# A change to a kernel

A Trainium2 kernel in Tile for eight cores. Each change is traced through the code before it is run; then its result is given, and at the end why.

## The inputs

From the reference program:

~~~python
D_MODEL = 1024
BATCH = 1
SEQ = 512
DEPTH = 2
GRID_W = 64
ROPE_THETA = 10000.0
ATTN_HEADS = 8
ATTN_KV_HEADS = 2
ATTN_HEAD_DIM = 64
ATTN_WIDTH = ATTN_HEADS * ATTN_HEAD_DIM
KV_WIDTH = ATTN_KV_HEADS * ATTN_HEAD_DIM
Q_BLOCK = 128
CONV_CH = D_MODEL - ATTN_WIDTH
CONV_WIDTH = 31
CONV_PAD = CONV_WIDTH // 2
L0_IN = ATTN_WIDTH + 2 * KV_WIDTH + 2 * CONV_CH
RET_HEADS = 4
RET_KEY_DIM = D_MODEL // RET_HEADS
RET_VAL_DIM = 2 * RET_KEY_DIM
RET_QK_WIDTH = RET_HEADS * RET_KEY_DIM
RET_V_WIDTH = RET_HEADS * RET_VAL_DIM
L1_IN = 2 * RET_QK_WIDTH + 2 * RET_V_WIDTH
RET_CHUNK = 128
FFN_HIDDEN = -(-8 * D_MODEL // (3 * 256)) * 256
DEEPNORM_ALPHA = (2 * DEPTH) ** 0.25
DEEPNORM_BETA = (8 * DEPTH) ** -0.25
LN_EPS = 1e-5
RMS_EPS = 1e-6
kernel_name = 'hybrid_attn_conv_retention_encoder'
~~~

The reference program's inputs, by name, type and shape, before any split over the cores:

~~~text
x: bfloat16 [1, 512, 1024]
l0_w_in: bfloat16 [1024, 1792]
l0_q_norm_g: bfloat16 [64]
l0_k_norm_g: bfloat16 [64]
l0_dw_w: bfloat16 [31, 512]
l0_dw_b: bfloat16 [512]
l0_conv_norm_g: bfloat16 [512]
l0_conv_norm_b: bfloat16 [512]
l0_w_out: bfloat16 [1024, 1024]
l0_ln_mix_g: bfloat16 [1024]
l0_ln_mix_b: bfloat16 [1024]
l0_ffn_w_gate: bfloat16 [1024, 2816]
l0_ffn_w_up: bfloat16 [1024, 2816]
l0_ffn_w_down: bfloat16 [2816, 1024]
l0_ln_ffn_g: bfloat16 [1024]
l0_ln_ffn_b: bfloat16 [1024]
l1_w_in: bfloat16 [1024, 6144]
l1_log_decay_fwd: bfloat16 [4]
l1_log_decay_bwd: bfloat16 [4]
l1_ret_norm_g: bfloat16 [2048]
l1_w_out: bfloat16 [2048, 1024]
l1_ln_mix_g: bfloat16 [1024]
l1_ln_mix_b: bfloat16 [1024]
l1_ffn_w_gate: bfloat16 [1024, 2816]
l1_ffn_w_up: bfloat16 [1024, 2816]
l1_ffn_w_down: bfloat16 [2816, 1024]
l1_ln_ffn_g: bfloat16 [1024]
l1_ln_ffn_b: bfloat16 [1024]
~~~

## The kernel

This version passes the check below.

~~~python
import numpy as np
import ml_dtypes
from concourse import bass, mybir
F32 = mybir.dt.float32
BF = mybir.dt.bfloat16
I32 = mybir.dt.int32
ACT = mybir.ActivationFunctionType
OP = mybir.AluOpType
AX = mybir.AxisListType
A8 = ("core_a", "core_b", "hbm")
G8 = [list(range(8))]
P = 128
ALPHA = 4.0 ** 0.25
LN_EPS = 1e-5
RMS_EPS = 1e-6
def input_shard_spec():
    col = (None, A8)
    row = (A8, None)
    return {
        "l0_ffn_w_gate": col, "l0_ffn_w_up": col, "l0_ffn_w_down": row,
        "l1_ffn_w_gate": col, "l1_ffn_w_up": col, "l1_ffn_w_down": row,
        "l0_dw_w": col, "l0_dw_b": (A8,),
        "l1_ret_norm_g": (A8,),
        "l1_log_decay_fwd": (("core_a", "core_b"),),
        "l1_log_decay_bwd": (("core_a", "core_b"),),
    }
def _angles(head_dim):
    t = np.arange(512)
    axis_dim = head_dim // 2
    inv = 10000.0 ** (-np.arange(0, axis_dim, 2, dtype=np.float64) / axis_dim)
    ang = np.concatenate([(t // 64)[:, None] * inv, (t % 64)[:, None] * inv], axis=-1)
    return ang.T
def kernel(tc, ins, outs):
    nc = tc.nc
    E = mybir.EngineType
    bf = lambda a: np.ascontiguousarray(a).astype(ml_dtypes.bfloat16)
    ang0 = _angles(64).T.reshape(4, 128, 32).transpose(1, 0, 2)
    tab0 = np.stack([np.cos(ang0), np.sin(ang0)], axis=2).astype(np.float32)
    ang1 = _angles(256)
    rope1 = np.stack([np.cos(ang1), np.sin(ang1)], axis=1)
    cmask = np.zeros((128, 64))
    cmask[np.arange(128), np.arange(128) % 64] = 0.5
    cst_d = nc.inline_tensor(bf(np.concatenate([np.eye(128), cmask], axis=1)), name="kconst_bf")
    tab0_d = nc.inline_tensor(np.ascontiguousarray(tab0), name="kconst_r0")
    rope1_d = nc.inline_tensor(bf(rope1), name="kconst_r1")
    x = ins["x"]
    w_in0 = ins["l0_w_in"]
    w_in1 = ins["l1_w_in"]
    kp = "(k p) f -> p k f"
    one = lambda v: v.rearrange("(o f) -> o f", o=1)
    import contextlib
    with contextlib.ExitStack() as st:
        sp = st.enter_context(tc.sbuf_pool(name="acts", bufs=1))
        tp = st.enter_context(tc.sbuf_pool(name="tmp", bufs=2))
        ps = st.enter_context(tc.psum_pool(name="ps", bufs=5))
        ph = st.enter_context(tc.psum_pool(name="ph", bufs=1))
        pss = st.enter_context(tc.psum_pool(name="pss", bufs=2))
        V = nc.vector
        S = nc.scalar
        G = nc.gpsimd
        mixA = sp.tile([64, 8, 64], BF, name="mixA")
        mixC = sp.tile([P, 8, 32], BF, name="mixC")
        ag1 = [sp.tile([P, 8, 8, w], BF, name=f"ag1_{i}") for i, w in enumerate((16, 16, 32))]
        ag2 = [sp.tile([P, 8, 8, w], BF, name=f"ag2_{i}") for i, w in enumerate((16, 16, 32))]
        ag3 = [sp.tile([P, 8, 8, w], BF, name=f"ag3_{i}") for i, w in enumerate((16, 16, 32))]
        rs0 = [sp.tile([P, 8, 256], BF, name=f"rs0_{h}") for h in range(2)]
        rs1 = [sp.tile([P, 8, n], BF, name=f"rs1_{i}") for i, n in enumerate((256, 128, 128))]
        gR = [sp.tile([P, 8, 2, 32], BF, name=f"gR_{h}") for h in range(2)]
        yR = [sp.tile([P, 8, 2, 32], BF, name=f"yR_{h}") for h in range(2)]
        fin = [sp.tile([n, 8, 256], BF, name=f"fin_{i}") for i, n in enumerate((128, 64, 64))]
        xh = [[sp.tile([P, 8, 16], BF, name=f"xh{l}_{i}") for i in range(2)] for l in range(3)]
        q0, q1 = slice(0, 16), slice(16, 32)
        shared = [mixA, mixC, *ag1, *ag2, *ag3, *rs0, *rs1, *gR, *yR, *fin]
        sched = st.enter_context(tc.manual_schedule(engines={E.PE, E.Activation, E.DVE, E.Pool, E.SP}))
        cc = st.enter_context(tc.collective(replica_groups=G8, shared_outs=[b[:] for b in shared], sems=len(shared)))
        semof = {id(b): s for b, s in zip(shared, cc.sems)}
        def send(dst, src_ap, pat, gather):
            kw = {"repeat": pat} if gather else {"rearrange": pat}
            s = semof[id(dst)]
            inc = cc.remote_dma_broadcast_einops(dst[:], src_ap, remote_sem=s, **kw)
            cc.wait_inc(s, inc, acquire=[dst[:]])
        last = [None]
        def mm(out, lhsT, rhs, start, stop):
            last[0] = nc.tensor.matmul(out, lhsT, rhs, start=start, stop=stop)
        def tr(out, in_, idn, **kw):
            last[0] = nc.tensor.transpose(out, in_, idn, **kw)
        DEP = mybir.DependencyInfo(mybir.DependencyClass.Sync, mybir.DependencyReason.DATA)
        bulk = []
        def pump(n=1):
            for _ in range(min(n, len(bulk))):
                d = bulk.pop(0)()
                if last[0] is not None:
                    tc.add_manual_dep(d.ins, last[0].ins.name, DEP, reason="bulk pacing")
        l0cm = tc.sbuf_pool(name="l0", bufs=1)
        l0 = l0cm.__enter__()
        cst = sp.tile([P, 192], BF, name="cst")
        ident = cst[:, 0:128]
        cmaskt = cst[:, 128:192]
        xs = l0.tile([P, 4, 1024], BF, name="xs")
        xo = l0.tile([64, 1024], BF, name="xo")
        wqkv = l0.tile([P, 8, 192], BF, name="wqkv")
        wag = l0.tile([P, 8, 128], BF, name="wag")
        tab0s = l0.tile([P, 4, 2, 32], F32, name="tab0s")
        r1 = sp.tile([P, 2, 512], BF, name="r1")
        vrE = l0.tile([17, 128], BF, name="vrE")
        vrL = sp.tile([82, 128], BF, name="vrL")
        gr = l0.tile([1, 128], BF, name="gr")
        lg = sp.tile([1, 2], BF, name="lg")
        wo0 = l0.tile([P, 8, 1024], BF, name="wo0")
        wz = sp.tile([P, 512], BF, name="wz")
        V.memset(wz[:], 0.0)
        V.memset(vrE[:], 0.0)
        V.memset(vrL[:], 0.0)
        for t in range(4):
            nc.sync.dma_start(out=xs[:, t, :], in_=x[0, t * 128:(t + 1) * 128, :])
        S.dma_start(out=cst[:], in_=cst_d[:, :])
        S.dma_start(out=lg[0:1, 0:1], in_=one(ins["l1_log_decay_fwd"][:]))
        S.dma_start(out=lg[0:1, 1:2], in_=one(ins["l1_log_decay_bwd"][:]))
        pid = nc.sync.partition_id()
        q_ = nc.sync
        q_.dma_start(out=wag[:, :, 0:64], in_=w_in0[:, bass.ds(pid * 64 + 768, 64)].rearrange(kp, p=P))
        q_.dma_start(out=wag[:, :, 64:128], in_=w_in0[:, bass.ds(pid * 64 + 1280, 64)].rearrange(kp, p=P))
        q_.dma_start(out=wqkv[:, :, 0:64], in_=w_in0[:, bass.ds(pid * 64, 64)].rearrange(kp, p=P))
        q_.dma_start(out=wqkv[:, :, 64:128], in_=w_in0[:, bass.ds((pid // 4) * 64 + 512, 64)].rearrange(kp, p=P))
        q_.dma_start(out=wqkv[:, :, 128:192], in_=w_in0[:, bass.ds((pid // 4) * 64 + 640, 64)].rearrange(kp, p=P))
        q_.dma_start(out=tab0s[:], in_=tab0_d[:, :, :, :])
        q_.dma_start(out=xo[0:32, :], in_=x[0, bass.ds(pid * 32, 32), :])
        q_.dma_start(out=xo[32:64, :], in_=x[0, bass.ds(pid * 32 + 256, 32), :])
        wo = ins["l0_w_out"]
        def load_wo0(a, b):
            for u in range(a, b):
                j, b_ = u // 2, 1 - u % 2
                q_.dma_start(out=wo0[b_ * 64:b_ * 64 + 64, 2 * j:2 * j + 2, :],
                             in_=wo[b_ * 512 + j * 128:b_ * 512 + (j + 1) * 128, :].rearrange("(r p) d -> p r d", p=64))
        load_wo0(0, 6)
        for i, n in enumerate(("l0_ln_mix_g", "l0_ln_mix_b", "l0_ln_ffn_g", "l0_ln_ffn_b",
                               "l1_ln_mix_g", "l1_ln_mix_b", "l1_ln_ffn_g", "l1_ln_ffn_b")):
            q_.dma_start(out=vrL[8 * i:8 * i + 8, :], in_=ins[n].rearrange("(a b) -> a b", b=128))
        for a in (0, 64):
            q_.dma_start(out=vrL[64:72, a:a + 64], in_=ins["l0_conv_norm_g"].rearrange("(a b) -> a b", b=64))
            q_.dma_start(out=vrL[72:80, a:a + 64], in_=ins["l0_conv_norm_b"].rearrange("(a b) -> a b", b=64))
        q_.dma_start(out=vrL[80:82, :], in_=ins["l1_ret_norm_g"].rearrange("(a b) -> a b", b=128))
        load_wo0(6, 8)
        ones = sp.tile([P, 256], BF, name="ones")
        conesd = ones[:, 0:128]
        conesv = ones[:, 128:256]
        crow = sp.tile([1, 3, 128], BF, name="crow")
        V.memset(crow[:, 0, :], 1.0)
        V.memset(crow[:, 1, :], 0.375)
        V.memset(crow[:, 2, :], 3.0)
        V.memset(ones[:, 0:128], 1.0 / 1024)
        V.memset(ones[:, 128:256], 1.0 / 512)
        cones2 = l0.tile([P, 128], BF, name="cones2")
        V.memset(cones2[:], 0.0)
        for a in (0, 64):
            V.memset(cones2[a:a + 64, a:a + 64], 1.0 / 512)
        zz = l0.tile([P, 544], BF, name="zz")
        V.memset(zz[:], 0.0)
        G.dma_start(out=gr[:, 0:64], in_=one(ins["l0_q_norm_g"][:]))
        G.dma_start(out=gr[:, 64:128], in_=one(ins["l0_k_norm_g"][:]))
        G.dma_start(out=vrE[0:15, :], in_=ins["l0_dw_w"][0:30, :].rearrange("(i s) c -> i (s c)", s=2))
        G.dma_start(out=vrE[15:16, 0:64], in_=ins["l0_dw_w"][30:31, :])
        for a in (0, 64):
            G.dma_start(out=vrE[16:17, a:a + 64], in_=one(ins["l0_dw_b"][:]))
        def B(out, in_):
            bulk.append(lambda: q_.dma_start(out=out, in_=in_))
        MW = (128, 128, 96)
        def plan_ffn(l):
            wg = sp.tile([P, 8, 352], BF, name="wg", tag="wg")
            wu = sp.tile([P, 8, 352], BF, name="wu", tag="wu")
            wd = sp.tile([P, 3, 1024], BF, name="wd", tag="wd")
            for k in (0, 4):
                for t, n in ((wg, "gate"), (wu, "up")):
                    B(t[:, k:k + 4, :], ins[f"l{l}_ffn_w_{n}"][k * 128:(k + 4) * 128, :].rearrange(kp, p=P))
            d = ins[f"l{l}_ffn_w_down"]
            B(wd[:, 0, :], d[0:128, :])
            B(wd[:, 1, :], d[128:256, :])
            B(wd[0:96, 2, :], d[256:352, :])
            return wg, wu, wd
        def newton(v, n, p0=0, p1=P, fill=()):
            fill = list(fill)
            f = lambda: fill.pop(0)() if fill else None
            mk = lambda nm: tp.tile([P, n], F32, name=nm, tag=f"{nm}{n}")[p0:p1]
            y, e, p, o = mk("nwy"), mk("nwe"), mk("nwp"), mk("nwo")
            V.tensor_scalar(out=y.bitcast(I32), in0=v.bitcast(I32), scalar1=-0.5, scalar2=float(0x5F3759DF),
                            op0=OP.mult, op1=OP.add)
            f()
            V.tensor_tensor(out=e, in0=y, in1=y, op=OP.mult)
            f()
            V.tensor_tensor(out=e, in0=e, in1=v, op=OP.mult)
            f()
            V.scalar_tensor_tensor(out=p, in0=e, scalar=-10.0 / 3.0, in1=e, op0=OP.add, op1=OP.mult)
            f()
            V.scalar_tensor_tensor(out=o, in0=p, scalar=5.0, in1=y, op0=OP.add, op1=OP.mult)
            while fill:
                f()
            return o
        vt = sp.tile([P, 82], F32, name="vt")
        vE = sp.tile([P, 17], F32, name="vE")
        def gc(i, n=32):
            return vt[:, i:i + 8].unsqueeze(2).to_broadcast([P, 8, n])
        vbox = []
        def prep_late():
            pv = pss.tile([P, 82], BF, name="pv", tag="st")
            tr(pv[:], vrL[:], ident[0:82, 0:82])
            vbox.append(pv[:])
        def vt_scale():
            gv = vt[:, 0:64].rearrange("p (l b c) -> p l b c", b=2, c=8)[:, :, 0, :]
            G.tensor_scalar(out=gv, in0=gv, scalar1=0.375, scalar2=None, op0=OP.mult)
            G.tensor_scalar(out=vt[:, 80:82], in0=vt[:, 80:82], scalar1=0.375, scalar2=None, op0=OP.mult)
        def warm(n, pool=pss, tag="st"):
            jk = pool.tile([P, 512], F32, name="jk", tag=tag)
            for _ in range(n):
                nc.tensor.matmul(jk[:], wz[:, 0:128], wz[:], start=True, stop=True)
        tw = l0.tile([1, 2], F32, name="tw")
        S.activation(out=tw[:], in_=crow[:, 0, 0:2], func=ACT.Exp)
        grb = l0.tile([P, 2, 2, 32], F32, name="grb")
        grn = l0.tile([P, 2, 32], F32, name="grn")
        Ct = l0.tile([P, 4, 2, 2, 32], F32, name="Ct")
        Sn = l0.tile([P, 4, 2, 2, 32], F32, name="Sn")
        diag = l0.tile([P, 16, 64], BF, name="diag")
        lgb = l0.tile([P, 2], F32, name="lgb")
        Dt = sp.tile([P, 896], BF, name="Dt")
        dl = l0.tile([P, 896], F32, name="dl")
        dn = l0.tile([P, 896], F32, name="dn")
        idA = sp.tile([P, 2, 128], BF, name="idA")
        xT = l0.tile([P, 8, 512], BF, name="xT")
        def x_tile(t, cp):
            pt = ps.tile([P, 8, 128], BF, name="pt", tag="mm")
            for k in range(8):
                tr(pt[:, k, :], xs[:, t, k * 128:(k + 1) * 128], ident)
            cp(xT[:, :, t * 128:(t + 1) * 128], pt[:])
        G.iota(dl[:], [[1, 896]], base=-384, channel_multiplier=-1, allow_small_or_imprecise_dtypes=True)
        warm(6)
        x_tile(0, V.tensor_copy)
        a_hi = float(np.float32(ALPHA).astype(ml_dtypes.bfloat16))
        V.tensor_scalar(out=idA[:, 0, :], in0=ident, scalar1=a_hi, scalar2=None, op0=OP.mult)
        V.tensor_scalar(out=idA[:, 1, :], in0=ident, scalar1=ALPHA - a_hi, scalar2=None, op0=OP.mult)
        x_tile(1, S.copy)
        pl = pss.tile([P, 2], F32, name="pl", tag="st")
        mm(pl[:], crow[:, 0, :], lg[:], True, True)
        warm(2)
        x_tile(2, V.tensor_copy)
        S.copy(lgb[:], pl[:])
        x_tile(3, V.tensor_copy)
        V.tensor_scalar(out=dn[:], in0=dl[:], scalar1=0.0, scalar2=lgb[:, 1:2], op0=OP.min, op1=OP.mult)
        V.tensor_scalar(out=dl[:], in0=dl[:], scalar1=0.0, scalar2=lgb[:, 0:1], op0=OP.max, op1=OP.mult)
        V.tensor_tensor(out=dl[:], in0=dl[:], in1=dn[:], op=OP.subtract)
        pgr = pss.tile([P, 128], F32, name="pgr", tag="st")
        mm(pgr[:, 0:64], crow[:, 1, :], gr[:, 0:64], True, True)
        mm(pgr[:, 64:128], crow[:, 2, :], gr[:, 64:128], True, True)
        S.copy(grb[:].rearrange("p g h d -> p (g h d)"), pgr[:])
        S.mul(grn[:], pgr[:].rearrange("p (g h d) -> p g h d", g=2, h=2)[:, :, 1, :], -1.0)
        pE = pss.tile([P, 17], BF, name="pE", tag="st")
        tr(pE[:], vrE[:], ident[0:17, 0:17])
        S.copy(vE[:], pE[:])
        G.tensor_tensor(out=diag[:], in0=cmaskt.unsqueeze(1).to_broadcast([P, 16, 64]),
                        in1=vE[:, 0:16].unsqueeze(2).to_broadcast([P, 16, 64]), op=OP.mult)
        tb = lambda i: tab0s[:, :, i, :].unsqueeze(2).to_broadcast([P, 4, 2, 32])
        gb = lambda ap: ap.unsqueeze(1).to_broadcast([P, 4, 2, 32])
        G.tensor_tensor(out=Sn[:, :, :, 0, :], in0=tb(1), in1=gb(grn[:]), op=OP.mult)
        G.tensor_tensor(out=Sn[:, :, :, 1, :], in0=tb(1), in1=gb(grb[:, :, 0, :]), op=OP.mult)
        G.tensor_tensor(out=Ct[:, :, :, 0, :], in0=tb(0), in1=gb(grb[:, :, 0, :]), op=OP.mult)
        G.tensor_tensor(out=Ct[:, :, :, 1, :], in0=tb(0), in1=gb(grb[:, :, 1, :]), op=OP.mult)
        pag = ps.tile([P, 512], F32, name="pag", tag="mm")
        for k in range(8):
            mm(pag[:], wag[:, k, :], xT[:, k, :], k == 0, k == 7)
        th = l0.tile([64, 512], F32, name="th")
        S.activation(out=th[:], in_=pag[64:128], func=ACT.Tanh, scale=0.5)
        S.activation(out=Dt[:], in_=dl[:], func=ACT.Exp)
        V.scalar_tensor_tensor(out=zz[0:64, 15:527], in0=th[:], scalar=1.0, in1=pag[0:64], op0=OP.add, op1=OP.mult)
        V.tensor_copy(zz[64:128, 14:526], zz[0:64, 15:527])
        qkT = l0.tile([64, 2, 512], BF, name="qkT")
        v0 = l0.tile([P, 4, 64], BF, name="v0")
        pq = []
        for h in range(2):
            pq_ = ps.tile([P, 2, 192], F32, name="pq", tag="mm")
            pq.append(pq_)
            for t in range(2):
                for k in range(8):
                    mm(pq_[:, t, :], xT[:, k, (2 * h + t) * 128:(2 * h + t + 1) * 128], wqkv[:, k, :], k == 0, k == 7)
        pcv = ps.tile([P, 256], F32, name="pcv", tag="mm")
        def conv(a, b):
            for u in range(a, b):
                i, h = divmod(u, 2)
                last[0] = nc.tensor.matmul(pcv[64 * h:64 * h + 64, :], diag[:, i, :], zz[:, 2 * i + 256 * h:2 * i + 256 * h + 256],
                                           start=i == 0, stop=i == 15, tile_position=(0, 64 * h))
        qkb = []
        v_ = l0.tile([P, 8], F32, name="v_")
        sqs = [l0.tile([P, 2, 128], F32, name=f"sqs{h}") for h in range(2)]
        pqs = [l0.tile([P, 2, 192], F32, name=f"pqs{h}") for h in range(2)]
        for h in range(2):
            S.copy(pqs[h][:], pq[h][:])
            S.activation(out=sqs[h][:], in_=pqs[h][:, :, 0:128], func=ACT.Square)
        rbox = [{}, {}]
        def rope_ops(h):
            pv4 = pqs[h][:, :, 0:128].rearrange("p t (g a d) -> p t g a d", g=2, a=2)
            t1 = l0.tile([P, 2, 2, 2, 32], F32, name="t1", tag="t1", bufs=2)
            t2 = l0.tile([P, 2, 2, 2, 32], F32, name="t2", tag="t2", bufs=2)
            f3 = lambda ap: ap.rearrange("p t g a d -> p t (g a d)")
            rbox[h]["t1"] = t1
            def prod():
                V.tensor_tensor(out=f3(t1[:]), in0=pqs[h][:, :, 0:128], in1=f3(Ct[:, 2 * h:2 * h + 2]), op=OP.mult)
            def half(a):
                return lambda: (V if h == 0 else G).tensor_tensor(out=t2[:, :, :, a, :], in0=pv4[:, :, :, 1 - a, :],
                                               in1=Sn[:, 2 * h:2 * h + 2, :, a, :], op=OP.mult)
            def summed():
                V.tensor_tensor(out=f3(t1[:]), in0=f3(t1[:]), in1=f3(t2[:]), op=OP.add)
            return [half(0), half(1), prod, summed]
        def sq_sum(h):
            V.tensor_reduce(out=v_[:, 4 * h:4 * h + 4], in_=sqs[h][:].rearrange("p t (g d) -> p (t g) d", g=2), axis=AX.X, op=OP.add)
        def rope_fin(fill):
            V.tensor_scalar(out=v_[:], in0=v_[:], scalar1=64 * RMS_EPS, scalar2=None, op0=OP.add)
            rq = newton(v_[:], 8, fill=fill)
            for h in range(2):
                t1 = rbox[h]["t1"]
                qb = l0.tile([P, 2, 2, 64], BF, name=f"qkb{h}")
                V.tensor_tensor(out=qb[:].rearrange("p t g d -> p (t g) d"), in0=t1[:].rearrange("p t g a d -> p (t g) (a d)"),
                                in1=rq[:, 4 * h:4 * h + 4].unsqueeze(2).to_broadcast([P, 4, 64]), op=OP.mult)
                qkb.append(qb)
        def qk_transpose(h, cp):
            pqt = ps.tile([64, 2, 256], BF, name="pqt", tag="mm")
            for g in range(2):
                for t in range(2):
                    tr(pqt[:, g, t * 128:(t + 1) * 128], qkb[h][:, t, g, :], ident)
            cp(qkT[:, :, h * 256:(h + 1) * 256], pqt[:])
        mixCs = l0.tile([P, 8, 32], BF, name="mixCs")
        pr = [l0.tile([P, 512], BF, name=f"pr{t}") for t in range(4)]
        pT = l0.tile([P, 4, 512], BF, name="pT")
        nm = l0.tile([P, 4], F32, name="nm")
        sm = l0.tile([P, 4], F32, name="sm")
        mixAs = l0.tile([64, 8, 64], BF, name="mixAs")
        psc = [None] * 4
        ptr = [None] * 4
        def score(t):
            psc[t] = ps.tile([P, 512], F32, name="psc", tag="mm")
            mm(psc[t][:], qkT[:, 0, t * 128:(t + 1) * 128], qkT[:, 1, :], True, True)
        def rowmax(t):
            V.tensor_reduce(out=nm[:, t:t + 1], in_=psc[t][:], axis=AX.X, op=OP.max, negate=True)
        def expo(t):
            S.activation(out=pr[t][:], in_=psc[t][:], func=ACT.Exp, bias=nm[:, t:t + 1], accum_out=sm[:, t:t + 1])
        def p_trans(t):
            ptr[t] = ps.tile([P, 4, 128], BF, name="ptr", tag="mm")
            for kt in range(4):
                tr(ptr[t][:, kt, :], pr[t][:, kt * 128:(kt + 1) * 128], ident)
        def p_copy(t, cp):
            cp(pT[:, :, t * 128:(t + 1) * 128], ptr[t][:])
        def pv_half(h, cp):
            ppv = ps.tile([64, 256], F32, name="ppv", tag="mm")
            for kt in range(4):
                mm(ppv[:], v0[:, kt, :], pT[:, kt, h * 256:(h + 1) * 256], kt == 0, kt == 3)
            cp(mixAs[:, :, h * 32:(h + 1) * 32], ppv[:].rearrange("p (s t) -> p s t", s=8))
        sqm = l0.tile([P, 8, 32], BF, name="sqm")
        zn = l0.tile([P, 8, 32], F32, name="zn")
        cz = l0.tile([P, 8, 64], BF, name="cz")
        cmu = l0.tile([P, 32], F32, name="cmu")
        cvv = l0.tile([P, 32], F32, name="cvv")
        cbox = {}
        bc64 = lambda ap: ap.unsqueeze(1).to_broadcast([P, 8, 32])
        cg = gc
        def conv_stat(i):
            for r in range(8):
                mm(cbox["p"][:, i, :], cones2[:], (mixC, sqm)[i][:, r, :], r == 0, r == 7)
        def conv_center():
            S.copy(cmu[:], cbox["p"][:, 0, :])
            S.copy(cvv[:], cbox["p"][:, 1, :])
            G.tensor_tensor(out=zn[:], in0=mixC[:], in1=bc64(cmu[:]), op=OP.subtract)
        wf0 = plan_ffn(0)
        B(r1[:], rope1_d[:, :, :])
        xoT = l0.tile([P, 8, 64], BF, name="xoT")
        def own_x():
            pxo = ps.tile([P, 8, 64], BF, name="pxo", tag="mm")
            for k in range(8):
                tr(pxo[:, k, :], xo[:, k * 128:(k + 1) * 128], ident[0:64, 0:64])
            S.copy(xoT[:], pxo[:])
        ro0, ro1 = rope_ops(0), rope_ops(1)
        ro0[0]()
        ro0[1]()
        sq_sum(0)
        ro0[2]()
        ro0[3]()
        ro1[0]()
        ro1[1]()
        ro1[2]()
        sq_sum(1)
        for h in range(2):
            G.tensor_copy(v0[:, 2 * h:2 * h + 2, :], pqs[h][:, :, 128:192])
        rope_fin([ro1[3]])
        conv(0, 8)
        own_x()
        conv(8, 16)
        conv(16, 32)
        S.activation(out=mixCs[:], in_=pcv[:].rearrange("p (s t) -> p s t", s=8), func=ACT.Identity, bias=vE[:, 16:17])
        send(mixC, mixCs[:], "R p S f -> S p R f", False)
        G.tensor_tensor(out=sqm[:], in0=mixC[:], in1=mixC[:], op=OP.mult)
        warm(3)
        qk_transpose(0, S.copy)
        qk_transpose(1, V.tensor_copy)
        warm(2)
        for t in range(4):
            score(t)
        for t in range(3):
            rowmax(t)
        cbox["p"] = pss.tile([P, 2, 32], F32, name="pcs", tag="st")
        conv_stat(0)
        conv_stat(1)
        prep_late()
        pump(3)
        expo(0)
        V.reciprocal(out=sm[:, 0:1], in_=sm[:, 0:1])
        rowmax(3)
        expo(1)
        expo(2)
        conv_center()
        expo(3)
        S.copy(vt[:], vbox[0])
        G.tensor_scalar(out=vt[:, 64:72], in0=vt[:, 64:72], scalar1=0.375, scalar2=None, op0=OP.mult)
        G.tensor_tensor(out=zn[:], in0=zn[:], in1=cg(64), op=OP.mult)
        vt_scale()
        warm(6, ps, "mm")
        m2 = l0.tile([P, 32], F32, name="cm2")
        def recip(t):
            V.reciprocal(out=sm[:, t:t + 1], in_=sm[:, t:t + 1])
        def scale_row(t):
            V.tensor_scalar(out=pr[t][:], in0=pr[t][:], scalar1=sm[:, t:t + 1], scalar2=None, op0=OP.mult)
        recip(1)
        scale_row(0)
        p_trans(0)
        p_copy(0, S.copy)
        S.activation(out=tw[:], in_=crow[:, 0, 0:2], func=ACT.Silu)
        scale_row(1)
        p_trans(1)
        recip(2)
        V.tensor_tensor(out=m2[:], in0=cmu[:], in1=cmu[:], op=OP.mult)
        scale_row(2)
        warm(1, ps, "mm")
        p_trans(2)
        recip(3)
        p_copy(1, V.tensor_copy)
        scale_row(3)
        V.scalar_tensor_tensor(out=cvv[:], in0=cvv[:], scalar=LN_EPS, in1=m2[:], op0=OP.add, op1=OP.subtract)
        warm(1, ps, "mm")
        p_trans(3)
        pv_half(0, S.copy)
        rsc = newton(cvv[:], 32, 0, P, [lambda: p_copy(2, V.tensor_copy), lambda: p_copy(3, V.tensor_copy)])
        pv_half(1, S.copy)
        send(mixA, mixAs[:], "R p S f -> S p R f", False)
        V.tensor_tensor(out=zn[:], in0=zn[:], in1=bc64(rsc), op=OP.mult)
        V.tensor_tensor(out=zn[:], in0=zn[:], in1=cg(72), op=OP.add)
        poh = [ph.tile([P, 8, 32], F32, name="poA", tag="hold"), ps.tile([P, 8, 32], F32, name="poB", tag="mm")]
        for h in range(2):
            for i in range(2):
                mm(poh[h][:], idA[:, i, :], xoT[:, :, 32 * h:32 * h + 32], i == 0, False)
        for h in range(2):
            S.activation(out=cz[64:128, :, 32 * h:32 * h + 32], in_=zn[64 * h:64 * h + 64], func=ACT.Silu)
        pump(99)
        warm(3)
        for h in range(2):
            V.tensor_copy(cz[0:64, :, 32 * h:32 * h + 32], mixA[:, :, 32 * h:32 * h + 32])
        def out0(h, d0, d1):
            for d in range(d0, d1):
                for r in range(8):
                    mm(poh[h][:, d, :], wo0[:, r, d * 128:(d + 1) * 128], cz[:, r, 32 * h:32 * h + 32], False, d == 7 and r == 7)
        out0(0, 0, 8)
        hl = [None, None]
        def ln_steps(h, yps, gi, bi, emit, late=False, w=32, xout=None, final=False, hook=(), pieces=None):
            box = {}
            bc = lambda ap: ap.unsqueeze(1).to_broadcast([P, 8, w])
            def s0():
                yb = tp.tile([P, 8, w], BF, name="yb", tag=f"yb{w}")
                ysq = tp.tile([P, 8, w], BF, name="ysq", tag=f"ysq{w}")
                S.copy(yb[:], yps())
                S.activation(out=ysq[:], in_=yps(), func=ACT.Square)
                box["b"] = (yb, ysq)
            def s1():
                pst = pss.tile([P, 2, w], F32, name="pst", tag="st")
                m2 = tp.tile([P, w], F32, name="m2", tag=f"m2{w}")
                vv = tp.tile([P, w], F32, name="vv", tag=f"vv{w}")
                mu = tp.tile([P, w], F32, name="mu", tag=f"mu{w}")
                d = tp.tile([P, 8, w], F32, name="d", tag=f"d{w}")
                def stat(i):
                    for c in range(8):
                        mm(pst[:, i, :], conesd, box["b"][i][:, c, :], c == 0, c == 7)
                stat(0)
                stat(1)
                V.tensor_copy(mu[:], pst[:, 0, :])
                V.tensor_tensor(out=m2[:], in0=mu[:], in1=mu[:], op=OP.mult)
                for f in hook[0:1]:
                    f()
                V.scalar_tensor_tensor(out=vv[:], in0=pst[:, 1, :], scalar=LN_EPS, in1=m2[:], op0=OP.add, op1=OP.subtract)
                for f in hook[1:]:
                    f()
                def sub():
                    V.tensor_tensor(out=d[:], in0=yps(), in1=bc(mu[:]), op=OP.subtract)
                    G.tensor_tensor(out=d[:], in0=d[:], in1=gc(gi, w), op=OP.mult)
                box["n"] = d, newton(vv[:], w, fill=[sub])
            def scaled():
                d, rs = box["n"]
                box["t"] = tp.tile([P, 8, w], F32, name="lt", tag=f"lt{w}")
                V.tensor_tensor(out=box["t"][:], in0=d[:], in1=bc(rs), op=OP.mult)
            def shifted():
                if final:
                    xb = tp.tile([P, w, 8], BF, name="xf", tag=f"xf{w}")
                    xv = xb[:].rearrange("p t c -> p c t")
                else:
                    xb = tp.tile([P, 8, w], BF, name="xb", tag="xb", bufs=4) if xout is None else xout
                    xv = xb[:]
                V.tensor_tensor(out=xv, in0=box["t"][:], in1=gc(bi, w), op=OP.add)
                box["x"] = xb
                if not late:
                    emit(h, xb)
                if xout is None and not final:
                    hl[h] = [(0, xb)]
            def s1b():
                if pieces is None:
                    scaled()
                    shifted()
                    return
                d, rs = box["n"]
                t = tp.tile([P, 8, w], F32, name="lt", tag=f"lt{w}")
                for i, xb in enumerate(pieces):
                    a = slice(16 * i, 16 * i + 16)
                    V.tensor_tensor(out=t[:, :, a], in0=d[:, :, a], in1=rs[:, a].unsqueeze(1).to_broadcast([P, 8, 16]), op=OP.mult)
                    V.tensor_tensor(out=xb[:], in0=t[:, :, a], in1=gc(bi, 16), op=OP.add)
                    emit(i, xb)
                hl[h] = [(0, pieces[0]), (16, pieces[1])]
            s1b.parts = [scaled, shifted]
            return [s0, s1, s1b, lambda: emit(h, box["x"])]
        def gather(agb):
            return lambda h, xb: send(agb[h], xb[:], "R p c t -> S p R c t", True)
        def interleave(main, side, at):
            at = dict(zip(at, side)) if side else {}
            for i, m in enumerate(main):
                if i in at:
                    at.pop(i)()
                m()
            for i in sorted(at):
                at[i]()
        def mix_norm(ypsA, ypsB, gi, agt, l):
            def piece(i):
                def emit(h, xb):
                    send(agt[i], xb[:], "R p c t -> S p R c t", True)
                return emit
            qs = [ln_steps(0, (lambda a=a: ypsA()[:, :, a:a + 16]), gi, gi + 8, piece(i), False, 16, xh[l][i])
                  for i, a in enumerate((0, 16))]
            hl[0] = [(0, xh[l][0]), (16, xh[l][1])]
            return qs[0], qs[1], ln_steps(1, ypsB, gi, gi + 8, piece(2))
        lnA, lnA2, lnB = mix_norm(lambda: poh[0][:], lambda: poh[1][:], 0, ag1, 0)
        lnA[0](); lnA2[0]()
        out0(1, 0, 3)
        lnA[1](); lnA[2]()
        out0(1, 3, 8)
        l0cm.__exit__(None, None, None)
        l1 = st.enter_context(tc.sbuf_pool(name="l1", bufs=1))
        w1a = l1.tile([P, 8, 512], BF, name="w1a")
        w1b = l1.tile([P, 8, 512], BF, name="w1b")
        hq = (pid // 2) * 256
        for t, o, c in ((w1b, 0, pid * 256 + 2048), (w1a, 256, hq + 1024), (w1a, 0, hq), (w1b, 256, pid * 256 + 4096)):
            for k in (0, 4):
                B(t[:, k:k + 4, o:o + 256], w_in1[k * 128:(k + 4) * 128, bass.ds(c, 256)].rearrange(kp, p=P))
        lnA2[1](); lnA2[2]()
        warm(7, ps, "mm")
        def ffn_gate(wf, m, box, xa, n):
            mw = MW[m]
            pg = ps.tile([P, 256], F32, name="pg", tag="mm")
            for k in range(8):
                mm(pg[0:mw, 0:n], wf[0][:, k, m * 128:m * 128 + mw], xa(k), k == 0, k == 7)
            sg = tp.tile([P, 256], F32, name="sg", tag="sg")
            S.activation(out=sg[0:mw, 0:n], in_=pg[0:mw, 0:n], func=ACT.Silu)
            box["sg"] = sg
        def ffn_up(wf, hT, m, box, xa, o, n):
            mw = MW[m]
            pu = ps.tile([P, 256], F32, name="pu", tag="mm")
            for k in range(8):
                mm(pu[0:mw, 0:n], wf[1][:, k, m * 128:m * 128 + mw], xa(k), k == 0, k == 7)
            V.tensor_tensor(out=hT[0:mw, m, o:o + n], in0=box["sg"][0:mw, 0:n], in1=pu[0:mw, 0:n], op=OP.mult)
        DG = ((0, 1, 2), (3, 4), (5, 6), (7,))
        def ffn_down_step(wf, hT, part, j, both, n, np_):
            wd = wf[2]
            pds = [ps.tile([P, 256], F32, name="pd", tag="mm") for _ in DG[j]]
            def contract(ms):
                for pd, d in zip(pds, DG[j]):
                    for m in ms:
                        mm(pd[:, 0:n], wd[0:MW[m], m, d * 128:(d + 1) * 128], hT[0:MW[m], m, 0:n], m == 0, m == 2)
            if j == 0:
                contract((0, 1))
                contract((2,))
            else:
                contract((0, 1, 2))
            for pd, d in zip(pds, DG[j]):
                cp = V.tensor_copy if both and d % 2 == 0 else S.copy
                cp(part[:, :, d, :].rearrange("p s (q t) -> p q s t", q=np_), pd[:, 0:n].rearrange("p (q s t) -> p q s t", q=np_, s=8))
        def ffn_half(pieces, wf, rsbuf, both, loads=None):
            hT = tp.tile([P, 3, 256], BF, name="hT", tag="hT")
            w = pieces[0][1].stop - pieces[0][1].start
            n, np_ = 8 * w, len(pieces)
            part = tp.tile([P, 8, 8, w * np_], BF, name="part", tag=f"part{w * np_}")
            box = {}
            steps = []
            for i, (xt, tk) in enumerate(pieces):
                xa = lambda k, xt=xt, tk=tk: xt[:, :, k, tk]
                for m in range(3):
                    steps += [lambda m=m, xa=xa: ffn_gate(wf, m, box, xa, n),
                              lambda m=m, xa=xa, i=i: ffn_up(wf, hT, m, box, xa, i * n, n)]
            steps += [lambda j=j: ffn_down_step(wf, hT, part, j, both, n * np_, np_) for j in range(3)]
            def fin_step():
                ffn_down_step(wf, hT, part, 3, both, n * np_, np_)
                send(rsbuf, part[:].rearrange("p s d t -> p s (d t)"), "R p S f -> S p R f", False)
            def paced(f, n):
                def go():
                    f()
                    pump(n)
                return go
            steps.append(fin_step)
            return [paced(f, c) for f, c in zip(steps, loads or (0,) * len(steps))]
        def ffn_ln(h, rsbuf, gi, bi, emit, late=False, tk=slice(0, 32), final=False, hook=(), split=None):
            box = {}
            w = tk.stop - tk.start
            def sm_():
                yp = (ph.tile([P, 8, w], F32, name="yp", tag="hold") if w == 32
                      else ps.tile([P, 8, w], F32, name="ypq", tag="mm"))
                o = yp[:].rearrange("p c t -> p (c t)")
                if len(hl[h]) == 1:
                    for i in range(2):
                        mm(yp[:], idA[:, i, :], hl[h][0][1][:, :, tk], i == 0, False)
                    for r in range(8):
                        mm(o, ident, rsbuf[:, r, :], False, r == 7)
                else:
                    for r in range(8):
                        mm(o, ident, rsbuf[:, r, :], r == 0, False)
                    for b, t in hl[h]:
                        for i in range(2):
                            mm(yp[:, :, b:b + 16], idA[:, i, :], t[:], False, b > 0 and i == 1)
                box["y"] = yp
                s[0]()
            s = ln_steps(h, lambda: box["y"][:], gi, bi, emit, late, w, None, final, hook, split)
            return [sm_, s[1], s[2]] + ([s[3]] if late else [])
        mA = ffn_half([(ag1[0], slice(0, 16)), (ag1[1], slice(0, 16))], wf0, rs0[0], True,
                      (1, 1, 1, 1, 0, 0, 0, 0, 1, 1, 1, 0, 0, 0, 0, 0))
        mB = ffn_half([(ag1[2], slice(0, 32))], wf0, rs0[1], False, (1, 1, 1, 1, 0, 0, 0, 0, 0, 0))
        wo1 = [l1.tile([P, 8, 1024], BF, name="wo1a"),
               l1.tile([P, 8, 1024], BF, name="wo1b")]
        wout1 = ins["l1_w_out"]
        for i in range(2):
            for k in range(8):
                B(wo1[i][:, k, :], wout1[i * 1024 + k * 128:i * 1024 + (k + 1) * 128, :])
        interleave(mA, lnB, (1, 4, 6))
        interleave(mB, ffn_ln(0, rs0[0], 16, 24, gather(ag2), split=xh[2]), (3, 4, 6))
        q1T = l1.tile([P, 2, 512], BF, name="q1T")
        k1T = l1.tile([P, 2, 512], BF, name="k1T")
        v1 = l1.tile([P, 4, 256], BF, name="v1")
        gs = [l1.tile([P, 8, 2, 32], BF, name=f"gs{h}") for h in range(2)]
        ys = [l1.tile([P, 8, 2, 32], BF, name=f"ys{h}") for h in range(2)]
        def proj_steps(h):
            hs = slice(h * 256, (h + 1) * 256)
            def pj(w, off, i, p_, n=0):
                o = p_[:, i, :].rearrange("p (s t) -> p s t", s=8)
                for a, x in ((0, ag2[0]), (16, ag2[1])) if h == 0 else ((0, ag2[2]),):
                    for k in range(8):
                        mm(o[:, :, a:a + 16] if h == 0 else p_[:, i, :], w[:, k, off + i * 128:off + (i + 1) * 128], x[:, :, k, :],
                           k == 0, k == 7)
                pump(n)
            def pj2(w, off, mid=None, n=(1, 1)):
                p_ = ps.tile([P, 2, 256], F32, name="pj", tag="mm")
                pj(w, off, 0, p_, n[0])
                if mid is not None:
                    mid()
                pj(w, off, 1, p_, n[1])
                return p_
            def rope(pq, dst):
                a = l1.tile([P, 2, 256], F32, name="ra", tag="ra", bufs=2)
                b = l1.tile([P, 2, 256], F32, name="rb", tag="rb", bufs=2)
                cb = r1[:, 0, hs].unsqueeze(1).to_broadcast([P, 2, 256])
                sb = r1[:, 1, hs].unsqueeze(1).to_broadcast([P, 2, 256])
                V.tensor_tensor(out=a[:], in0=pq[:], in1=cb, op=OP.mult)
                V.tensor_tensor(out=b[:], in0=pq[:], in1=sb, op=OP.mult)
                V.tensor_tensor(out=dst[:, 0, hs], in0=a[:, 0, :], in1=b[:, 1, :], op=OP.subtract)
                V.tensor_tensor(out=dst[:, 1, hs], in0=a[:, 1, :], in1=b[:, 0, :], op=OP.add)
            def gate(pg, mid=None):
                sg = l1.tile([P, 2, 256], F32, name="sgg", tag="sgg", bufs=1)
                S.activation(out=sg[:], in_=pg[:], func=ACT.Silu)
                if mid is not None:
                    mid()
                for i in range(2):
                    S.mul(gs[h][:, :, i, :], sg[:, i, :].rearrange("p (s t) -> p s t", s=8), vt[:, 80 + i:81 + i])
                send(gR[h], gs[h][:], "R p S i t -> S p R i t", False)
            def v_copy(pv_):
                vT = l1.tile([P, 2, 256], BF, name="vT", tag="vT", bufs=2)
                S.copy(vT[:], pv_[:])
                return vT
            def v_trans(vT):
                pvt = ps.tile([P, 2, 256], BF, name="pvt", tag="mm")
                for t in range(2):
                    for i in range(2):
                        tr(pvt[:, t, i * 128:(i + 1) * 128], vT[:, i, t * 128:(t + 1) * 128], ident)
                S.copy(v1[:, 2 * h:2 * h + 2, :], pvt[:])
            return pj, pj2, rope, gate, v_copy, v_trans
        l2 = ffn_ln(1, rs0[1], 16, 24, lambda h, xb: gather(ag2)(2, xb))
        pj, pj2, rope, gate, v_copy, v_trans = proj_steps(0)
        wf1 = plan_ffn(1)
        pk_ = pj2(w1a, 256, None, (2, 1))
        rope(pk_, k1T)
        l2[0]()
        pv_ = pj2(w1b, 0, l2[1])
        vT = v_copy(pv_)
        pq_ = pj2(w1a, 0, lambda: v_trans(vT), (1, 0))
        l2[2]()
        rope(pq_, q1T)
        pg_ = pj2(w1b, 256, None, (1, 1))
        gate(pg_)
        pj, pj2, rope, gate, v_copy, v_trans = proj_steps(1)
        sTs = [l1.tile([P, 4, 256], BF, name=f"sT{h}") for h in range(2)]
        def ret_s(h, kk):
            pk = ps.tile([P, 2, 256], F32, name="pk", tag="mm")
            for j in range(2):
                kt = 2 * kk + j
                for i in range(2):
                    mm(pk[:, j, :], k1T[:, i, kt * 128:(kt + 1) * 128], q1T[:, i, h * 256:(h + 1) * 256], i == 0, i == 1)
            for j in range(2):
                kt = 2 * kk + j
                o = 384 - 128 * kt + 256 * h
                V.scalar_tensor_tensor(out=sTs[h][:, kt, :], in0=pk[:, j, :], scalar=1.0 / 16.0, in1=Dt[:, o:o + 256],
                                       op0=OP.mult, op1=OP.mult)
        def ret_y(h):
            sT = sTs[h]
            for i in range(2):
                py = ps.tile([P, 256], F32, name="py", tag="mm")
                for kt in range(4):
                    mm(py[:], v1[:, kt, i * 128:(i + 1) * 128], sT[:, kt, :], kt == 0, kt == 3)
                S.copy(ys[h][:, :, i, :], py[:].rearrange("p (s t) -> p s t", s=8))
            send(yR[h], ys[h][:], "R p S i t -> S p R i t", False)
        f4 = lambda ap, n=4: ap.rearrange("p (h r) i t -> p h (r i) t", h=n)
        b4 = lambda ap: ap.unsqueeze(2).to_broadcast([P, 4, 4, 32])
        def gn_square(h):
            ysq = l1.tile([P, 8, 2, 32], BF, name="ysqr", tag="ysqr", bufs=2)
            S.activation(out=ysq[:], in_=yR[h][:], func=ACT.Square)
            return ysq
        def gn_stats(h, ysq):
            pm = pss.tile([P, 2, 4, 32], F32, name="pm", tag="st")
            for w, t in enumerate((yR[h], ysq)):
                g = t.rearrange("p (a r) i t -> p r i a t", r=2)
                for c in range(4):
                    mm(pm[:, w], conesv, g[:, c // 2, c % 2], c == 0, c == 3)
            return pm
        def gn_start(h, pm):
            yn = l1.tile([P, 8, 2, 32], F32, name="yn", tag="yn", bufs=2)
            mean = pm[:, 0].rearrange("p a t -> p (a t)")
            m2 = tp.tile([P, 128], F32, name="m2", tag="m2g")
            vv = tp.tile([P, 128], F32, name="vv", tag="vvg")
            S.activation(out=m2[:], in_=mean, func=ACT.Square)
            V.tensor_tensor(out=f4(yn[:]), in0=f4(yR[h][:]), in1=b4(pm[:, 0]), op=OP.subtract)
            G.tensor_tensor(out=yn[:], in0=yn[:], in1=gR[h][:], op=OP.mult)
            V.scalar_tensor_tensor(out=vv[:], in0=pm[:, 1].rearrange("p a t -> p (a t)"), scalar=LN_EPS, in1=m2[:],
                                   op0=OP.add, op1=OP.subtract)
            rr = newton(vv[:], 128)
            return yn, b4(rr.rearrange("p (a t) -> p a t", a=4))
        def gn_end(h, yn, rb):
            ynb = [l1.tile([P, 4, 2, 32], BF, name=f"ynb{a}", tag=f"ynb{a}", bufs=2) for a in range(2)]
            for a in range(2):
                V.tensor_tensor(out=f4(ynb[a][:], 2), in0=f4(yn[:, 4 * a:4 * a + 4], 2), in1=rb[:, 2 * a:2 * a + 2], op=OP.mult)
            return ynb
        def out1_res(h):
            po1 = ph.tile([P, 8, 32], F32, name="po1", tag="hold") if h == 0 else ps.tile([P, 8, 32], F32, name="po1b", tag="mm")
            for b, t in hl[h]:
                for i in range(2):
                    mm(po1[:, :, b:b + 16] if h == 0 else po1[:], idA[:, i, :], t[:], i == 0 and b == 0, False)
            return po1
        def out1(po1, ynb, mid=None):
            def contract(d, a):
                for c in range(8):
                    mm(po1[:, d, :], wo1[a][:, c, d * 128:(d + 1) * 128], ynb[a][:, c // 2, c % 2, :], False,
                       d == 7 and a == 1 and c == 7)
            contract(0, 0)
            contract(1, 0)
            contract(0, 1)
            if mid is not None:
                mid()
            contract(1, 1)
            for d in range(2, 8):
                contract(d, 0)
                contract(d, 1)
        pk_ = pj2(w1a, 256, None, (2, 1))
        rope(pk_, k1T)
        ret_s(0, 0)
        pv_ = pj2(w1b, 0, None, (2, 1))
        vT = v_copy(pv_)
        ret_s(0, 1)
        pq_ = pj2(w1a, 0, lambda: v_trans(vT), (1, 0))
        rope(pq_, q1T)
        ret_y(0)
        pg_ = ps.tile([P, 2, 256], F32, name="pgB", tag="mm")
        pj(w1b, 256, 0, pg_)
        pump(2)
        ret_s(1, 0)
        ret_s(1, 1)
        gnA = gn_stats(0, gn_square(0))
        nA = gn_start(0, gnA)
        ret_y(1)
        pj(w1b, 256, 1, pg_)
        gb = {}
        gate(pg_, lambda: gb.update(q=gn_square(1)))
        nA = gn_end(0, *nA)
        poA = out1_res(0)
        pB = {"y": out1_res(1)}
        warm(3)
        def mid_out():
            gb["s"] = gn_stats(1, gb["q"])
            pump(99)
        out1(poA, nA, mid_out)
        nB = gn_end(1, *gn_start(1, gb["s"]))
        l3, l3c, l3b = mix_norm(lambda: poA[:], lambda: pB["y"][:], 32, ag3, 1)
        l3[0](); l3c[0](); l3[1](); l3[2](); l3c[1](); l3c[2]()
        out1(pB["y"], nB)
        def out_fn(i, base, w):
            m = 4 * w
            def go(h, xf):
                rows = xf[:].rearrange("p t (j a) -> p a (t j)", a=2)
                pf = ps.tile([P, 2, 128], BF, name="pf", tag="mm")
                for a in range(2):
                    tr(pf[0:m, a, :], rows[:, a, :], ident)
                fo = tp.tile([P, 256], BF, name="fo", tag="fo")
                (S.copy if i == 1 else V.tensor_copy)(fo[0:m, :], pf[0:m].rearrange("p a b -> p (a b)"))
                send(fin[i], fo[0:m, :], "R p f -> S p R f", True)
                dst = outs[0][0, 256 * h:256 * h + 256, :].rearrange("(r t) d -> r t d", t=32)[:, base:base + w, :]
                dst = dst.rearrange("r t (j f) -> (t j) r f", j=4)
                for b, e, eng in (((0, 32, nc.sync), (32, 64, nc.scalar)) if i == 2 else ((0, m, nc.sync),)):
                    eng.dma_start(out=dst[b:e], in_=fin[i][b:e])
            return go
        mA = ffn_half([(ag3[0], slice(0, 16)), (ag3[1], slice(0, 16))], wf1, rs1[0], True)
        mB = ffn_half([(ag3[2], q0)], wf1, rs1[1], False) + ffn_half([(ag3[2], q1)], wf1, rs1[2], True)
        lA = ffn_ln(0, rs1[0], 48, 56, out_fn(0, 0, 32), True, final=True)
        l0_ = ffn_ln(1, rs1[1], 48, 56, out_fn(1, 0, 16), True, q0, True)
        l1_ = ffn_ln(1, rs1[2], 48, 56, out_fn(2, 16, 16), False, q1, True, l0_[2].parts)
        interleave(mA, l3b, (1, 4, 6))
        interleave(mB, lA[:3], (5, 7, 9))
        l0_[0]()
        lA[3]()
        warm(2)
        l0_[1]()
        l1_[0]()
        l1_[1]()
        l0_[3]()
        l1_[2]()
~~~

## The check

Each version is built for the chip and then run in the instruction-level simulator with its race detector on. The run must end, and the outputs must be finite and agree with the reference within bounds. A version can fail by a data race, a semaphore race, a deadlock, NaN or inf, wrong values, a read of memory that it has not written, or a refusal by the build. The simulator fills memory that was never written with NaN and refuses most reads of bytes that still belong to an earlier tile. Tile gives a tile its slot at its first write; tiles of one tag take their slots in the order in which the code first writes them, while other ready work may be reordered; a deadlock over slots is found when the kernel is built. The race detector takes semaphore waits and drains, with what follows from them, as order. Queue order serves between TensorE's matmuls and transposes, except in the row-tile case below; on another engine it does not order a compute instruction's write after an earlier compute instruction's read, whatever the distance. It also counts as data races, when nothing orders them, two engines on one PSUM bank and 32-partition quadrant, reads included; two matmuls from different row tiles of one tiling mode into one bank and quadrant; and two Pool instructions in which different Q7 cores both read or both write the same 16 partitions, the cores being counted from each operand's start partition. A wait on an engine's compute instruction covers its earlier compute instructions. Most reads of SBUF or PSUM bytes last written under another tensor's name are refused, padding included.

## Change 1, to the kernel above

~~~diff
--- before.py
+++ after.py
@@ -197,6 +197,8 @@
             return o
         vt = sp.tile([P, 82], F32, name="vt")
         vE = sp.tile([P, 17], F32, name="vE")
+        def table(f):
+            S.activation(out=tw[:], in_=crow[:, 0, 0:2], func=f)
         def gc(i, n=32):
             return vt[:, i:i + 8].unsqueeze(2).to_broadcast([P, 8, n])
         vbox = []
@@ -212,7 +214,7 @@
             jk = pool.tile([P, 512], F32, name="jk", tag=tag)
             for _ in range(n):
                 nc.tensor.matmul(jk[:], wz[:, 0:128], wz[:], start=True, stop=True)
-        tw = l0.tile([1, 2], F32, name="tw")
+        tw = sp.tile([1, 2], F32, name="tw")
         S.activation(out=tw[:], in_=crow[:, 0, 0:2], func=ACT.Exp)
         grb = l0.tile([P, 2, 2, 32], F32, name="grb")
         grn = l0.tile([P, 2, 32], F32, name="grn")
@@ -427,7 +429,7 @@
         scale_row(0)
         p_trans(0)
         p_copy(0, S.copy)
-        S.activation(out=tw[:], in_=crow[:, 0, 0:2], func=ACT.Silu)
+        table(ACT.Silu)
         scale_row(1)
         p_trans(1)
         recip(2)
@@ -453,6 +455,7 @@
                 mm(poh[h][:], idA[:, i, :], xoT[:, :, 32 * h:32 * h + 32], i == 0, False)
         for h in range(2):
             S.activation(out=cz[64:128, :, 32 * h:32 * h + 32], in_=zn[64 * h:64 * h + 64], func=ACT.Silu)
+        table(ACT.Sqrt)
         pump(99)
         warm(3)
         for h in range(2):
@@ -463,7 +466,7 @@
                     mm(poh[h][:, d, :], wo0[:, r, d * 128:(d + 1) * 128], cz[:, r, 32 * h:32 * h + 32], False, d == 7 and r == 7)
         out0(0, 0, 8)
         hl = [None, None]
-        def ln_steps(h, yps, gi, bi, emit, late=False, w=32, xout=None, final=False, hook=(), pieces=None):
+        def ln_steps(h, yps, gi, bi, emit, late=False, w=32, xout=None, final=False, hook=(), pieces=None, root=False):
             box = {}
             bc = lambda ap: ap.unsqueeze(1).to_broadcast([P, 8, w])
             def s0():
@@ -483,6 +486,21 @@
                         mm(pst[:, i, :], conesd, box["b"][i][:, c, :], c == 0, c == 7)
                 stat(0)
                 stat(1)
+                if root:
+                    sd = tp.tile([P, w], F32, name="sd", tag=f"sd{w}")
+                    S.activation(out=m2[:], in_=pst[:, 0, :], func=ACT.Square)
+                    V.tensor_copy(mu[:], pst[:, 0, :])
+                    for f in hook[0:1]:
+                        f()
+                    V.tensor_tensor(out=d[:], in0=yps(), in1=bc(mu[:]), op=OP.subtract)
+                    V.scalar_tensor_tensor(out=vv[:], in0=pst[:, 1, :], scalar=LN_EPS, in1=m2[:], op0=OP.add, op1=OP.subtract)
+                    G.tensor_tensor(out=d[:], in0=d[:], in1=gc(gi, w), op=OP.mult)
+                    S.activation(out=sd[:], in_=vv[:], func=ACT.Sqrt, scale=0.140625)
+                    for f in hook[1:]:
+                        f()
+                    V.reciprocal(out=sd[:], in_=sd[:])
+                    box["n"] = d, sd[:]
+                    return
                 V.tensor_copy(mu[:], pst[:, 0, :])
                 V.tensor_tensor(out=m2[:], in0=mu[:], in1=mu[:], op=OP.mult)
                 for f in hook[0:1]:
@@ -541,14 +559,16 @@
                 def emit(h, xb):
                     send(agt[i], xb[:], "R p c t -> S p R c t", True)
                 return emit
-            qs = [ln_steps(0, (lambda a=a: ypsA()[:, :, a:a + 16]), gi, gi + 8, piece(i), False, 16, xh[l][i])
+            qs = [ln_steps(0, (lambda a=a: ypsA()[:, :, a:a + 16]), gi, gi + 8, piece(i), False, 16, xh[l][i], root=i == 0 or l == 1)
                   for i, a in enumerate((0, 16))]
             hl[0] = [(0, xh[l][0]), (16, xh[l][1])]
             return qs[0], qs[1], ln_steps(1, ypsB, gi, gi + 8, piece(2))
         lnA, lnA2, lnB = mix_norm(lambda: poh[0][:], lambda: poh[1][:], 0, ag1, 0)
         lnA[0](); lnA2[0]()
         out0(1, 0, 3)
-        lnA[1](); lnA[2]()
+        lnA[1]()
+        table(ACT.Silu)
+        lnA[2]()
         out0(1, 3, 8)
         l0cm.__exit__(None, None, None)
         l1 = st.enter_context(tc.sbuf_pool(name="l1", bufs=1))
@@ -613,7 +633,7 @@
                 return go
             steps.append(fin_step)
             return [paced(f, c) for f, c in zip(steps, loads or (0,) * len(steps))]
-        def ffn_ln(h, rsbuf, gi, bi, emit, late=False, tk=slice(0, 32), final=False, hook=(), split=None):
+        def ffn_ln(h, rsbuf, gi, bi, emit, late=False, tk=slice(0, 32), final=False, hook=(), split=None, root=False):
             box = {}
             w = tk.stop - tk.start
             def sm_():
@@ -633,7 +653,7 @@
                             mm(yp[:, :, b:b + 16], idA[:, i, :], t[:], False, b > 0 and i == 1)
                 box["y"] = yp
                 s[0]()
-            s = ln_steps(h, lambda: box["y"][:], gi, bi, emit, late, w, None, final, hook, split)
+            s = ln_steps(h, lambda: box["y"][:], gi, bi, emit, late, w, None, final, hook, split, root)
             return [sm_, s[1], s[2]] + ([s[3]] if late else [])
         mA = ffn_half([(ag1[0], slice(0, 16)), (ag1[1], slice(0, 16))], wf0, rs0[0], True,
                       (1, 1, 1, 1, 0, 0, 0, 0, 1, 1, 1, 0, 0, 0, 0, 0))
@@ -799,6 +819,7 @@
         pj(w1b, 256, 1, pg_)
         gb = {}
         gate(pg_, lambda: gb.update(q=gn_square(1)))
+        table(ACT.Sqrt)
         nA = gn_end(0, *nA)
         poA = out1_res(0)
         pB = {"y": out1_res(1)}
@@ -810,6 +831,7 @@
         nB = gn_end(1, *gn_start(1, gb["s"]))
         l3, l3c, l3b = mix_norm(lambda: poA[:], lambda: pB["y"][:], 32, ag3, 1)
         l3[0](); l3c[0](); l3[1](); l3[2](); l3c[1](); l3c[2]()
+        table(ACT.Silu)
         out1(pB["y"], nB)
         def out_fn(i, base, w):
             m = 4 * w
@@ -828,9 +850,14 @@
             return go
         mA = ffn_half([(ag3[0], slice(0, 16)), (ag3[1], slice(0, 16))], wf1, rs1[0], True)
         mB = ffn_half([(ag3[2], q0)], wf1, rs1[1], False) + ffn_half([(ag3[2], q1)], wf1, rs1[2], True)
+        up = mB[15]
+        def last_up():
+            up()
+            table(ACT.Sqrt)
+        mB[15] = last_up
         lA = ffn_ln(0, rs1[0], 48, 56, out_fn(0, 0, 32), True, final=True)
-        l0_ = ffn_ln(1, rs1[1], 48, 56, out_fn(1, 0, 16), True, q0, True)
-        l1_ = ffn_ln(1, rs1[2], 48, 56, out_fn(2, 16, 16), False, q1, True, l0_[2].parts)
+        l0_ = ffn_ln(1, rs1[1], 48, 56, out_fn(1, 0, 16), True, q0, True, root=True)
+        l1_ = ffn_ln(1, rs1[2], 48, 56, out_fn(2, 16, 16), False, q1, True, l0_[2].parts, root=True)
         interleave(mA, l3b, (1, 4, 6))
         interleave(mB, lA[:3], (5, 7, 9))
         l0_[0]()
~~~

### Trace

1. The hunks, in order.
   - `table(f)` writes `tw` from `crow[:, 0, 0:2]` on ScalarE.
   - `tw` moves from pool `l0` to `sp`, still [1, 2] F32.
   - The inline Silu activation becomes `table(ACT.Silu)`.
   - `table(ACT.Sqrt)` is added after the two `cz` activations.
   - `ln_steps` gains `root`, with a branch that uses a new `tp` tile `sd` (tag `sd{w}`) and reads `pst` on ScalarE and VectorE.
   - `mix_norm` sets `root=i == 0 or l == 1`, and a `table(ACT.Silu)` goes between `lnA[1]()` and `lnA[2]()`.
   - `ffn_ln` passes `root` on.
   - `table(ACT.Sqrt)` follows the second `gate`, and `table(ACT.Silu)` follows the `l3` steps.
   - `mB[15]` is wrapped; `l0_` and `l1_` get `root=True`.

2. Lifetime of `tw`. Four of the calls (after `gate`, after `l3`, in `mB[15]`, and any other late one) come near or after `l0cm.__exit__(None, None, None)`. Would they write into memory that now belongs to `w1a` or `wo1`? The declaration is now `tw = sp.tile([1, 2], F32, name="tw")`, and `sp` lives to the end of the stack. `crow = sp.tile([1, 3, 128], ...)` is also in `sp`, and row 0 was set by `V.memset(crow[:, 0, :], 1.0)` before the first call. `table` is defined above `tw` but called only after `tw` exists, so the closure resolves. Nothing reads `tw`. Its writes are all from ScalarE and Tile tracks the write-after-write, so this place holds.

3. Arithmetic of the root branch. `newton` starts from v and returns `(p + 5) * y`, which lacks a factor 0.375; this is why `vt_scale` multiplies the gammas at offsets 0, 16, 32 and 48 by 0.375. The old result is therefore rsqrt(v)/0.375. The new one is `sd = sqrt(0.140625 * vv)`, and 0.140625 = 0.375 * 0.375, so sd = 0.375 * sqrt(v) and its reciprocal is rsqrt(v)/0.375. The gammas used by root are `gi` = 0 (lnA), 32 (l3, l3c) and 48 (l0_, l1_), all scaled. `vv` = (E[y²] + 1e-5) - mean², the same value as before. The scale applies before the function, as the Trainium skill's ScalarE page states: out = func(scale * in + bias). That page also advises Sqrt on ScalarE with a reciprocal on VectorE. It warns that the sqrt budget is loose (65536 ULP) but reports 58 ULP measured on [1, 2); that is negligible beside bf16 outputs. Values agree.

4. Does any path feed Sqrt an unwritten or negative input? `m2` is written whole by the Square on `pst[:, 0, :]`, `mu` by `V.tensor_copy`, `vv` by the `scalar_tensor_tensor`, and `sd` by the Sqrt before `V.reciprocal(out=sd[:], in_=sd[:])`. Each is [P, 16] and fully covered. The variance of residual activations is far from zero beside bf16 rounding, and the `LN_EPS` term is kept.

5. PSUM banks. `S.activation(out=m2[:], in_=pst[:, 0, :], ...)` and `V.tensor_copy(mu[:], pst[:, 0, :])` read the same bank from two engines. The check counts that as a race if unordered, and the Trainium skill's PSUM page says that read against read collides. Is it ordered? Both go through the one tile `pst`, and Tile serializes any same-bank pair of two engines within a tensor. It therefore puts a semaphore from the Square to the copy. The next VectorE read, of `pst[:, 1, :]`, follows on the same side. For `yps()`: in lnA, `d = yps() - mu` reads bank `poh[0]` on VectorE after the ScalarE copies and squares of lnA[0] and lnA2[0] on that same tile, tracked likewise. Meanwhile `out0(1, ...)` writes `poh[1]`, another tile and so another bank. That question closes on the tracker.

6. The hooks. `l1_` has `hook = l0_[2].parts`, that is `[scaled, shifted]` of `l0_`. In the root branch `hook[0]` runs after the `mu` copy and `hook[1]` after the Sqrt. `scaled` reads `box["n"]` of `l0_`, set in `l0_[1]()`, which is called earlier; the early `return` comes after the assignment. `rs` is `sd[:]`, an AP [P, 16], so `bc(rs)` gives [P, 8, 16] as it did for `newton`'s result. `shifted` then writes `xf16` and sets `box["x"]`, which `l0_[3]()` emits after `l1_[1]()`. Both hooks still run exactly once.

7. Slots and deadlock. Tag `sd16` has two slots. First writes come in the order lnA, l3, l3c, l0_, l1_. The slot of lnA is freed by lnA[2]; l3's is freed by `l3[2]()` before l3c's write; so l0_ takes a freed one. When l1_ writes its `sd`, the previous user of that slot (l3c) is finished, and the last reader of l0_'s `sd` (`scaled`) precedes it. `d16`, `m216`, `vv16` and `mu16` have one use per call as before, at most two live. `sd32` is never made, since every root call has w = 16. With program order on each queue, the chain Square → copy → subtract → vv → Sqrt → reciprocal waits only on earlier instructions: PE produces `pst` first, and no PE instruction before it waits on these. `G` multiplies `d` after the VectorE subtract. No backward edge arises.

8. Index 15 of `mB`. A one-piece `ffn_half` gives 6 gate/up steps, 3 down steps and 1 `fin_step`, 10 in all; two lists concatenate to 20. Entries 10 to 15 are gate0, up0, gate1, up1, gate2, up2, so 15 is the last `ffn_up`. `up = mB[15]` holds the original, so `last_up` does not call itself. No later Silu occurs; `interleave` reads the list afterwards.

9. Operands and arguments. `ffn_ln` calls `ln_steps(h, ..., late, w, None, final, hook, split, root)`, matching the parameter order `late, w, xout, final, hook, pieces, root`. All new outputs are fp32 in SBUF, ScalarE and VectorE may read PSUM, and GpSimd touches only `d` and `vt` in SBUF, each core on its own partitions. Scalar `0.140625` is an immediate. Space grows by two 64-byte `sd16` slots plus `tw` in `sp`, too little to sum.

10. Activation tables. A function whose set is not active writes garbage, the Trainium skill's table pages warn, but a compiler pass puts a load before every activation that needs one. lnA2 stays on `newton`, so the early return to Silu costs nothing in values. With `tw` in `sp`, misplaced `table` calls could only cost time.

11. Remaining: `cc` semaphores. `send` calls keep their order, count and buffers; `pump` still depends on `last[0]`, which `table` does not touch.

12. Weighing: no fault was met. The riskiest new access is the pair of ScalarE and VectorE reads of `pst[:, 0, :]` in one bank, closed by Tile ordering accesses within that one tile. The late writes to `tw` are closed by `tw = sp.tile(...)`. The forecast is that the version ends with correct values.

Verdict before the run: it passes the check (chance of passing: 90 in 100).

### Result

The version passed the check.

## Why change 1 passed

A near version deadlocked:

~~~text
concourse.bass_interp.DeadlockException: Deadlock detected!
Core 0, ins I-788, BassTilePoolBoundary (release boundary of pool l0) from kernel.py::573 deadlocked waiting for instruction I-2485, InstActivation from kernel.py::201 to complete in instruction I-788
Core 0, ins I-788, BassTilePoolBoundary (release boundary of pool l0) from kernel.py::573 deadlocked waiting for instruction I-1660, InstActivation from kernel.py::201 to complete in instruction I-788
Core 0, ins I-789, BassTilePoolBoundary (alloc boundary of pool l1) from kernel.py::574 deadlocked waiting for instruction I-788, BassTilePoolBoundary (release boundary of pool l0) from kernel.py::573 to complete in instruction I-789
[cut]
~~~

From that version to this one:

~~~diff
--- before.py
+++ after.py
@@ -215,5 +215,5 @@
             for _ in range(n):
                 nc.tensor.matmul(jk[:], wz[:, 0:128], wz[:], start=True, stop=True)
-        tw = l0.tile([1, 2], F32, name="tw")
+        tw = sp.tile([1, 2], F32, name="tw")
         S.activation(out=tw[:], in_=crow[:, 0, 0:2], func=ACT.Exp)
         grb = l0.tile([P, 2, 2, 32], F32, name="grb")
~~~

The place most easily broken is `tw`, the dummy target of `table(f)`. Of the six `table` calls, three come after `l0cm.__exit__(None, None, None)`: the `table(ACT.Sqrt)` after `gate`, the `table(ACT.Silu)` after the `l3` steps, and the one in `last_up`. `tw = sp.tile([1, 2], F32, name="tw")` keeps them right, because `sp` stays open until the stack unwinds.

The near version differs only in `tw = l0.tile(...)`. Its message says that I-788, the release boundary of pool l0, waits for I-2485 and I-1660, both InstActivation from the line in `table`, and that I-789, the alloc boundary of l1, waits for I-788. The rule that the message fits: a pool's release waits for every instruction that uses its tiles. Both ids are above 788 and 789, so these activations were traced after the boundary. They likely stand behind it and close the cycle, since `gate`, before the first late call, writes tiles of `l1` on ScalarE; the lines shown do not print that half. The message does not say which of the three late calls the two ids are.

The rest holds too. `scale=0.140625` is 0.375 squared, so the reciprocal gives rsqrt(v)/0.375, which the gammas scaled in `vt_scale` expect. Tile orders the ScalarE and VectorE reads of the one tile `pst`.

On a chip. No chip run of this version is shown, and a pass in the simulator leaves that open.

The trace in hindsight. The forecast was right. Step 2 decided it: it put `tw` in `sp` and saw that late calls would otherwise use a closed pool. It feared writes into memory of `w1a` or `wo1`; the near version's run shows a build deadlock instead.

Step 2 is false in its count: "Four of the calls". Three calls follow the exit: after `gate`, after `l3`, and in `last_up`; the other three come before it. The other numbers recount correctly: index 15 of `mB` is the last `ffn_up` of the second half, 0.375 squared is 0.140625, and an `sd16` row is 64 bytes.

The pass settles, in the simulator, the doubts over the two reads of `pst`, the `sd16` slots and the values after Sqrt.

To carry over. When a helper that writes a scratch tile gains calls later in the kernel, check that the tile's pool is still open at the last call; in Tile the pool's release waits for every user, so a late one can deadlock the build.
